# A change to a kernel

A Trainium2 kernel in raw Bass. Each change is traced through the code before it is run; then its result is given, and at the end why.

## The inputs

From the reference program:

~~~python
D_MODEL = 1024
BATCH = 1
SEQ = 256
DEPTH = 2
D_FF = 2816
DN_HEADS = 4
DN_HEAD_DIM = 128
DN_KEY_DIM = DN_HEADS * DN_HEAD_DIM
DN_VAL_DIM = DN_HEADS * DN_HEAD_DIM
DN_CONV = 4
DN_CHUNK = 64
CV_CHANNELS = 512
CV_KERNEL = 31
MLA_HEADS = 4
MLA_Q_LORA = 384
MLA_KV_LORA = 256
MLA_NOPE = 128
MLA_ROPE = 64
MLA_V = 128
ATTN_BLOCK = 128
ROPE_THETA = 10000.0
N_BRANCHES = 3
DEEPNORM_ALPHA = (2 * DEPTH) ** 0.25
DEEPNORM_BETA = (8 * DEPTH) ** -0.25
NORM_EPS = 1e-5
IN_SIZES = (DN_KEY_DIM, DN_KEY_DIM, DN_VAL_DIM, DN_VAL_DIM, DN_HEADS, DN_HEADS,
            2 * CV_CHANNELS, MLA_Q_LORA, MLA_KV_LORA, MLA_ROPE, N_BRANCHES * D_MODEL)
D_IN = sum(IN_SIZES)
N_MIXERS = 2
CONV_WIDTH = 3
ATTN_GROUPS = ((128, 1), (512, 4), (2048, 16))
N_GROUPS = len(ATTN_GROUPS)
HEADS_PER_GROUP = 5
HEAD_DIM = 64
ATTN_WIDTH = N_GROUPS * HEADS_PER_GROUP * HEAD_DIM
N_EXPERTS = 8
TOP_K = 2
D_FF_EXPERT = 2816
RMS_EPS = 1e-6
N_EVEN = (DEPTH + 1) // 2
N_ODD = DEPTH // 2
def setup_inputs(seed=0):
    out = dict(first_inputs(seed))
    for name, value in second_inputs(seed + 1).items():
        if name != "x":
            out[name + "_2"] = value
    return out
def setup_inputs(seed=0):
    import zlib
    import numpy as np
    out = dict(_drawn_inputs(seed))
    spreads = {}
    factors = {'b_gate': 8.0,
     'dn_a_log': 2.888,
     'dn_norm_w': 18.223,
     'cv_glu_b': 7.794,
     'cv_dw_b': 6.033,
     'cv_ln_g': 8.0,
     'cv_ln_b': 8.0,
     'cv_b_pw2': 4.579,
     'mla_q_norm_w': 8.0,
     'mla_kv_norm_w': 8.0}
    for name, (base, spread) in spreads.items():
        noise = np.random.default_rng([zlib.crc32(name.encode()), seed]).standard_normal(out[name].shape)
        drawn = base * np.exp(spread * noise) if base else spread * noise
        out[name] = jnp.asarray(drawn.astype(out[name].dtype))
    for name, factor in factors.items():
        out[name] = (out[name] * factor).astype(out[name].dtype)
    return out
~~~

## The kernel

This version passes the check below. Parts that the changes do not touch are left out, as marked.

~~~python
from contextlib import ExitStack
import numpy as np
import concourse.bass as bass
from concourse import mybir
F32 = mybir.dt.float32
F32R = mybir.dt.float32r
I32 = mybir.dt.int32
ALU = mybir.AluOpType
ACT = mybir.ActivationFunctionType
AX = mybir.AxisListType
P = 128
SEQ, D, DEPTH = 256, 1024, 2
TT = SEQ // P
# ... lines 14 to 16 left out
FB = FSTEP // P
# ... lines 18 to 37 left out
ITEMS = 16
# ... lines 39 to 116 left out
def build(nc, a, out):
    with ExitStack() as ctx:
# ... lines 119 to 139 left out
        mod_sum = sb("mod_sum", [P, 3 * D])
        H = sb("H", [P, TT, D])
        ht_at = nc.sbuf_base
        HT = sb("HT", [P, KD, SEQ])
        ffn_tmp = sb("ffn_tmp", [P, 2 * FB * SEQ])
# ... lines 145 to 171 left out
        arena = sb("arena", [P, 21552])
# ... lines 173 to 179 left out
        banks = ctx.enter_context(nc.psum_tensor("banks", [P, 8, 512], F32))
        acc = banks[:, 0:4, :].rearrange("p (t n) c -> p t (n c)", t=TT)
        act_t = v3(ffn_tmp, FB * SEQ, FB, SEQ)
# ... lines 183 to 194 left out
        def expert_tile(name, rest=False):
            dims = expert_shape(name)
            if name == "d5":
                return v3(mod_rest if rest else mod_sum, 1024, *dims)
# ... lines 199 to 231 left out
        z_tok = v3(mod_sum, 2048, TT, HEADS * HD)
# ... lines 233 to 238 left out
        cv_acc = v3(ffn_tmp, 0, CB, SEQ)
        merged = v3(mod_sum, 0, KD, SEQ)
        branch = v3(ffn_tmp, 0, 2, SEQ)
# ... lines 242 to 271 left out
        a_t = v3(mod_sum, 0, 2, AW)
        a_t2 = v3(mod_unit, 0, 2, AW)
        diag = v3(mod_unit, 0, KD, P)
        experts_sum = v3(arena, 2048, TT, D)
# ... lines 276 to 279 left out
        item_hot, item_tmp = v3(mod_sum, 0, ITEMS, NE), v3(mod_sum, 128, ITEMS, NE)
        item_slot, item_gate = v3(mod_sum, 256, TT, ITEMS), v3(mod_sum, 288, TT, ITEMS)
        item_expert, item_pass = mod_sum[:, 320:336], mod_sum[:, 360:376]
        passes, first_item, end_item = mod_sum[:, 336:344], mod_sum[:, 344:352], mod_sum[:, 352:360]
        count_up = mod_sum[:, 384:512]
        token_rank = v3(mod_sum, 512, TT, NE)
        counts, more = mod_sum[:, 528:536], mod_sum[:, 536:544]
        plan = mod_sum[:, 544:544 + ITEMS + 1].bitcast(I32)
        gate_row = row_g
# ... lines 289 to 318 left out
        mod_summed, mod_col_done = sem("mod_summed"), sem("mod_col_done")
        panel_in = [sem("panel0_in"), sem("panel1_in")]
        norm_in, param_in = sem("norm_in"), sem("param_in")
        var_ready, std_ready, norm_done = sem("var_ready"), sem("std_ready"), sem("norm_done")
# ... lines 323 to 353 left out
        diag_ready, grow_done, grow_ready, conv_ready = sem("diag_ready"), sem("grow_done"), sem("grow_ready"), sem("conv_ready")
# ... lines 355 to 362 left out
        slots_taken, scattered, sum_done = sem("slots_taken"), sem("scattered"), sem("sum_done")
# ... lines 364 to 376 left out
        def expert_done(i, name, before=False):
            return i * E_LOADS + load_number(name) + 1 - (E_LOADS if before else 0)
        def expert_half(i, name, h, before=False):
# ... lines 380 to 409 left out
        def _(sp):
            def row(ap):
                return ap.to_broadcast([P, ap.shape[-1]])
            def columns(s):
                return slice(s * FSTEP, (s + 1) * FSTEP) if isinstance(s, int) else bass.ds(s * FSTEP, FSTEP)
# ... lines 415 to 420 left out
            def down_load(down, n, s):
                sp.wait_ge(down_low, n + s + 1)
                blocks = slice(s * FB, (s + 1) * FB) if isinstance(s, int) else bass.ds(s * FB, FB)
                sp.dma_start(down_w[:], down[:, blocks, :]).then_inc(down_in, 16)
            def ffn_loads(gate, up, down, n, mod=None, extra=None):
                def mod_load(s):
                    if mod is not None:
                        source, m = mod
# ... lines 429 to 448 left out
            def of_layer(name, l):
                w = a[name][bass.ds(l, 1)]
# ... lines 451 to 480 left out
            def panel_load(pieces, parity, l=None, use_name=None):
                at = 0
                for name, r0, nr, c0, cols in pieces:
                    k = -(-nr // P)
                    src = a[name][bass.ds(l, 1), r0:r0 + nr, c0:c0 + cols] if l is not None else a[name][0:1, r0:r0 + nr, c0:c0 + cols]
# ... lines 486 to 497 left out
            def split_load(pieces, use, l):
                name, r0, nr, c0, cols = pieces[0]
                src = a[name][bass.ds(l, 1), r0:r0 + nr, c0:c0 + cols].rearrange("o (k p) n -> p (o k) n", p=P)
# ... lines 501 to 524 left out
            def norm_loads(which, l):
                sp.dma_start(row_g[:], row(a[which + "_g"][bass.ds(l, 1), :])).then_inc(norm_in, 16)
                sp.dma_start(row_b[:], row(a[which + "_b"][bass.ds(l, 1), :])).then_inc(norm_in, 16)
            def param_loads(l):
                def to(at, n, name, pat, **kw):
                    sp.dma_start(rows[at:at + n, 0, :], a[name][bass.ds(l, 1)].rearrange(pat, **kw)).then_inc(param_in, 16)
# ... lines 531 to 539 left out
                sp.dma_start(rows[0:TAPS * CB, 1, :],
                             a["cv_dw_w"][bass.ds(l, 1)].rearrange("o j (b p) -> (o j b) p", p=P)).then_inc(param_in, 16)
                sp.dma_start(norm_row[:], row(a["dn_norm_w"][bass.ds(l, 1), :])).then_inc(param_in, 16)
                sp.dma_start(head_rows[:, 0:HEADS], row(a["dn_a_log"][bass.ds(l, 1), :])).then_inc(param_in, 16)
                sp.dma_start(head_rows[:, HEADS:], row(a["dn_dt_bias"][bass.ds(l, 1), :])).then_inc(param_in, 16)
            sp.dma_start(H[:], a["x"][0].rearrange("(t p) d -> p t d", p=P)).then_inc(setup_in, 16)
# ... lines 546 to 553 left out
            for l in range(DEPTH):
                n = l * FFN_LAYER
                mod = a["mod_w_2"][bass.ds(l, 1)]
# ... lines 557 to 559 left out
                ffn_loads(of_layer("ffn1_w_gate", l), of_layer("ffn1_w_up", l), of_layer("ffn1_w_down", l), n,
                          (mod[:, 0].rearrange("o (k p) n -> p (o k) n", p=P), l * 2), first_extra)
# ... lines 562 to 570 left out
                ffn_loads(of_layer("ffn2_w_gate", l), of_layer("ffn2_w_up", l), of_layer("ffn2_w_down", l), n + NS,
                          (mod[:, 1].rearrange("o (k p) n -> p (o k) n", p=P), l * 2 + 1), lambda: norm_loads("ln3", l))
# ... lines 573 to 590 left out
            last_item = sp.value_load(plan[0:1, ITEMS:ITEMS + 1], min_val=3, max_val=ITEMS - 2)
            def expert(i):
                e = sp.value_load(plan[0:1, i:i + 1] if isinstance(i, int) else plan[0:1, bass.ds(i, 1)], min_val=0, max_val=NE - 1)
                return [a[name][0, bass.ds(e, 1)].rearrange("o (k p) n -> p (o k) n", p=P)
# ... lines 595 to 604 left out
            with sp.Fori(0, last_item) as i:
# ... lines 606 to 612 left out
            sources = expert(last_item)
            for name in E_ORDER[:15] + ["d5"]:
                expert_fetch(last_item, name, sources)
            sp.wait_ge(norm_done, (DEPTH * LN_LAYER + 1) * TT)
            sp.dma_start(row_b[:], row(a["final_g_2"].rearrange("(o d) -> o d", o=1))).then_inc(norm_in, 16)
            for t in range(TT):
                sp.wait_ge(out_ready, 1 + DEPTH * LN_LAYER + t + 1)
                sp.dma_start(out[0, t * P:(t + 1) * P, :], H[:, t, :]).then_inc(stored, 16)
# ... lines 621 to 794 left out
        def expert_turn_pe(pe, s, step):
            pe.wait_ge(unit_ready, step + 2)
            for f in range(expert_cols(s) // P):
                last = turn(banks[:, 3, f * P:(f + 1) * P], ffn_tmp[:, E_WIDTH + f * P:E_WIDTH + (f + 1) * P])
# ... lines 799 to 821 left out
        def expert_pe(pe, i, final=False):
# ... lines 823 to 829 left out
            expert_turn_pe(pe, 0, at)
            expert_up_pe(pe, i, 1, at + 2)
            expert_down_pe(pe, i, 0, at)
            for s in range(2, E_STEPS):
                expert_gate_pe(pe, i, s, at + s + 1)
                expert_turn_pe(pe, s - 1, at + s - 1)
                expert_up_pe(pe, i, s, at + s + 1)
                if s == E_STEPS - 2 and not final:
                    gather_pe(pe, i + 1)
                expert_down_pe(pe, i, s - 1, at + s - 1)
            expert_turn_pe(pe, E_STEPS - 1, at + E_STEPS - 1)
            if not final:
                pe.wait_ge(x_low, (i + 1 + FFNS) * 2 + 2)
                expert_gate_pe(pe, i, 0, at + E_STEPS + 1)
            expert_down_pe(pe, i, E_STEPS - 1, at + E_STEPS - 1, 2 if final else 0)
            if not final:
                expert_up_pe(pe, i, 0, at + E_STEPS + 1)
            pe.wait_ge(slots_split, DEPTH + i + 1)
            pe.wait_ge(weigh_taken, LOWS_END + i + 1)
            if not final:
                pe.wait_ge(x_ready, SECOND_END[1] + i + 2)
            for t in range(TT):
                for c in range(2):
                    bank = banks[:, (2, 6)[t] + c, :]
                    mm(bank, weighT[:, t, :], slot_out[:, c * 512:(c + 1) * 512], start=True, stop=False)
                    last = mm(bank.rearrange("p (a b) -> p a b", a=4), weighT[:, t, :], slot_rest(c), start=False, stop=True)
                last.then_inc(scattered, 1)
        def spin(bank, n):
            for _ in range(n):
                mm(banks[:, bank, :], ident[:], level[:, 0:4, :].rearrange("p i c -> p (i c)"), start=True, stop=True)
        def mod_pe(pe, m, columns, blocks=range(24)):
            pe.wait_ge(mod_summed, m + 1)
            for i, b in enumerate(blocks):
                last = mm(columns[:, i:i + 1], mod_sum[:, b * P:(b + 1) * P], ones[:, 0:1], start=True, stop=True)
            return last
        def turn_h(pe, done, fill=0, mod=None):
            for t in range(TT):
# ... lines 867 to 873 stand in the diff
                    if t == 1 and half == 0:
                        pe.wait_ge(norm_half, done // 2 + 1)
                    elif t == 1:
                        pe.wait_ge(norm_done, done + 2)
                    for j in range(4):
                        b = 4 * half + j
# ... lines 880 to 886 stand in the diff
            act.wait_ge(done, n + s + 1)
            for half in halves(tile):
                act_fn(weights[0][:, half, :], tile[:, half, :], ACT.Copy).then_inc(high, 1)
        def halves(tile):
            k = tile.shape[1] // 2
            return slice(0, k), slice(k, 2 * k)
        def gate_act(act, n, s):
            panel_high(act, n, s, gate_in, gate_done, gate_w, gate_parts, gate_high)
        def up_act(act, n, s):
            panel_high(act, n, s, up_in, up_done, up_w, up_parts, up_high)
        def down_act(act, n, s):
            panel_high(act, n, s, down_in, down_done, down_w, down_parts, down_high)
        def turned_tile(t):
            bank = (6, 4)[t]
            return banks[:, bank:bank + 2, :].rearrange("p h (j c) -> p (h j) c", j=4)
        def turned_act(act, before):
            act.wait_ge(turned, before + 2)
            act_fn(x_parts[0][:, :, 0:P], turned_tile(0), ACT.Copy).then_inc(x_high, 1)
            for half, done in ((slice(0, 4), x_half), (slice(4, 8), x_high)):
                act.wait_ge(turned, before + 2 + half.stop // 4)
                act_fn(x_parts[0][:, half, P:], turned_tile(1)[:, half, :], ACT.Copy).then_inc(done, 1)
        def x_high_act(act, x=x_parts, width=SEQ):
            for half in halves(HT):
                act_fn(x[0][:, half, :], HT[:, half, 0:width], ACT.Copy).then_inc(x_high, 1)
        def silu_act(act, n, s, width, bank=4):
            act.wait_ge(gate_done, n + s + 2)
            act.wait_ge(unit_ready, n + s + 1)
            act_fn(ffn_tmp[:, 0:width], banks[:, bank, 0:width], ACT.Silu).then_inc(silu_done, 1)
        def rest_act(act, dst, bank):
            act_fn(v3(ffn_tmp, dst, FB, SEQ), banks[:, bank:bank + FB, SEQ:], ACT.Copy).then_inc(rest_copied, 1)
        def ffn_act(act, n, last_down=last_down_parts):
            def step(s, first=False, final=False):
                if final or first:
                    silu_act(act, n, s, FB * SEQ, FIRST_BANK if first else 4)
                else:
                    act.wait_ge(gate_done, n + s + 2)
                    act.wait_ge(unit_ready, n + s + 1)
# ... lines 924 to 926 left out
                else:
                    gate_act(act, n, s + 1)
                    if not first:
                        act.wait_ge(gate_added, wide_steps(n, s) + 1)
                        act_fn(ffn_tmp[:, 0:FB * SEQ], ffn_tmp[:, 0:FB * SEQ], ACT.Silu).then_inc(silu_done, 1)
# ... lines 932 to 954 left out
        def expert_silu_act(act, i, s, step, width):
            act.wait_ge(expert_used, expert_half(i, f"g{s}", 1))
            act.wait_ge(unit_ready, step + 1)
            act_fn(ffn_tmp[:, 0:width], banks[:, 4, 0:width], ACT.Silu).then_inc(silu_done, 1)
# ... lines 959 to 992 left out
        def mod_act(act, m, columns):
            act.wait_ge(mod_col_done, m + 1)
            act_fn(mod_col[:, bass.ds(m * 24, columns.shape[1])], columns, ACT.Copy)
        def std_act(act, m, eps, tiles=range(TT)):
            for t in tiles:
                act.wait_ge(var_ready, m * TT - TT + t + 1)
# ... lines 999 to 1004 left out
        tt, ts, stt = nc.vector.tensor_tensor, nc.vector.tensor_scalar, nc.vector.scalar_tensor_tensor
# ... lines 1006 to 1009 left out
        def mod_vec(dve, m, j, cols):
            dve.wait_ge(mod_in, (m * MOD_UNITS + j) * 16 + 16)
            ts(mod_sum[:, cols], mod_w[:, 0, :], misc_col[:, 0:1], None, ALU.mult)
            for k in range(1, KD):
                dve.drain()
                stt(mod_sum[:, cols], mod_w[:, k, :], misc_col[:, k:k + 1], mod_sum[:, cols], ALU.mult, ALU.add)
# ... lines 1016 to 1041 left out
        def unit_vec(dve, n, s, width):
            dve.wait_ge(silu_done, n + s + 2)
            dve.wait_ge(up_done, n + s + 2)
            tt(v3(ffn_tmp, FB * SEQ, width), ffn_tmp[:, 0:width], banks[:, 6, 0:width], ALU.mult).then_inc(unit_ready, 1)
        def add_rest(dst, bank):
            half = v3(ffn_tmp, dst, FB, SEQ)
# ... lines 1048 to 1051 left out
        def unit_wide_vec(dve, n, s):
# ... lines 1053 to 1056 left out
            tt(act_t, v3(ffn_tmp, 0, FB, SEQ), act_t, ALU.mult).then_inc(unit_ready, 1)
        def ffn_vec(dve, n, m=None, last_down=last_down_parts):
            def step(s, final=False):
# ... lines 1060 to 1062 left out
                if m is not None and not final:
                    mod_vec(dve, m, s + 1, bass.ds(s * MOD_COLS + MOD_COLS, MOD_COLS))
# ... lines 1065 to 1090 left out
            with dve.Fori(1, NS - 1) as s:
                step(s)
            step(NS - 1, True)
        def expert_low_vec(dve, i, name, skipped=0, which=(0, 1)):
            tile, rest, high = expert_tile(name), expert_tile(name, True), expert_high(name)
            for h in which:
                half = halves(tile)[h]
                dve.wait_ge(expert_hi, (E_AT + expert_done(i, name)) * 2 - 1 + h)
                tt(rest[:, half, :], tile[:, half, :], high[:, half, :].bitcast(F32), ALU.subtract).then_inc(expert_lo, 1 if h else 1 + skipped)
        def expert_unit_vec(dve, i, s, step, width):
            dve.wait_ge(silu_done, step + 2)
            dve.wait_ge(expert_used, expert_half(i, f"u{s}", 1))
            tt(ffn_tmp[:, E_WIDTH:E_WIDTH + width], ffn_tmp[:, 0:width], banks[:, 5, 0:width], ALU.mult).then_inc(unit_ready, 1)
        def expert_rest_vec(dve, s, step):
            blocks = expert_cols(s) // P
            dve.wait_ge(unit_high, step + 1)
            tt(slot_unit_parts[1][:, 0:blocks, :], banks[:, 3, 0:blocks * P].rearrange("p (f c) -> p f c", f=blocks),
               slot_unit_parts[0][:, 0:blocks, :].bitcast(F32), ALU.subtract).then_inc(act_ready, 1)
        def expert_vec(dve, i, last=False):
            at = E_AT + i * E_STEPS
            expert_low_vec(dve, i, "u1")
            for s in range(1, E_STEPS - 1):
                expert_rest_vec(dve, s - 1, at + s - 1)
                if s == 1:
                    expert_low_vec(dve, i, "d0")
                expert_low_vec(dve, i, f"g{s + 1}")
                expert_unit_vec(dve, i, s, at + s, expert_cols(s))
                expert_low_vec(dve, i, f"u{s + 1}")
                expert_low_vec(dve, i, f"d{s}")
            final = E_STEPS - 1
            expert_rest_vec(dve, final - 1, at + final - 1)
            if not last:
                expert_low_vec(dve, i, "g0", which=(0,))
            expert_unit_vec(dve, i, final, at + final, expert_cols(final))
            if not last:
                x_low_vec(dve, i + FFNS + 1, slot_x_parts, P)
                expert_low_vec(dve, i, "g0", which=(1,))
# ... lines 1128 to 1133 stand in the diff
                slots_vec(dve, i)
                expert_low_vec(dve, i + 1, "g1")
                expert_unit_vec(dve, i, 0, at + E_STEPS, E_WIDTH)
        def slots_vec(dve, i):
            for c in range(2):
                dve.wait_ge(slots_taken, USED_END + i * 2 + c + 1)
                last = tt(slot_rest(c), banks[:, c, :].rearrange("p (a b) -> p a b", a=4),
                          slot_out[:, c * 512:(c + 1) * 512].bitcast(F32).rearrange("p (a b) -> p a b", a=4), ALU.subtract)
            last.then_inc(slots_split, 1)
        def layer_norm(dve, m, scale, whole):
            for t in range(TT):
                if t == 0:
                    dve.wait_ge(tile_done, m)
                else:
                    dve.wait_ge(*whole)
                stt(H[:, t, :], H[:, t, :], scale, acc[:, t, :], ALU.mult, ALU.add)
                dve.drain()
                for half in range(2):
                    nc.vector.bn_stats(stats[:, t, half, :], H[:, t, half * 512:(half + 1) * 512])
                dve.drain()
                nc.vector.bn_aggr(moments[:, t, :], stats[:, t, :, :])
                dve.drain().then_inc(var_ready, 1)
                dve.wait_ge(norm_in, m * 32)
                stt(H[:, t, :], H[:, t, :], moments[:, t, 0:1], row_g[:], ALU.subtract, ALU.mult)
                dve.wait_ge(std_ready, m * TT - TT + t + 1)
                nc.vector.reciprocal(spread[:, t, 1:2], spread[:, t, 0:1])
                dve.drain()
                if t == 0:
                    stt(H[:, t, :], H[:, t, :], spread[:, t, 1:2], row_b[:], ALU.mult, ALU.add).then_inc(norm_done, 1)
                else:
                    stt(H[:, t, 0:512], H[:, t, 0:512], spread[:, t, 1:2], row_b[:, 0:512], ALU.mult, ALU.add).then_inc(norm_half, 1)
                    stt(H[:, t, 512:D], H[:, t, 512:D], spread[:, t, 1:2], row_b[:, 512:D], ALU.mult, ALU.add).then_inc(norm_done, 1)
        def mixer_pe(pe, l):
            def panel_ready(use):
                pe.wait_ge(panel_in[use % 2], l * LANDED_LAYER[use % 2] + landed(use))
                return panel[use % 2]
            def pair_bank(i):
# ... lines 1171 to 1187 left out
            def turn_tile(t, bank):
                pe.wait_ge(norm_done, l * 6 + 2 + t + 1)
                for half in range(2):
                    for j in range(4):
                        b = 4 * half + j
                        last = turn(banks[:, bank + half, j * P:(j + 1) * P], H[:, t, b * P:(b + 1) * P])
# ... lines 1194 to 1202 left out
            mod_pe(pe, l * 2, banks[:, 5, 256:264], range(16, 24))
# ... lines 1204 to 1239 left out
            mod_pe(pe, l * 2, banks[:, 5, 0:16], range(16)).then_inc(mod_col_done, 1)
# ... lines 1241 to 1485 left out
        def param_act(act, l):
            act.wait_ge(param_turned, l + 1)
            act_fn(pcol[:, 0:ROWS], banks[:, 5, 0:ROWS], ACT.Copy)
            act_fn(mod_col[:, bass.ds(l * 48 + 16, 8)], banks[:, 5, 256:264], ACT.Copy)
# ... lines 1490 to 1699 left out
        def mixer_vec(dve, l):
# ... lines 1701 to 1722 left out
            for part_ in (PI_A, PI_B, PI_C):
                dve.drain()
                stt(angle, turns, -part_, angle, ALU.mult, ALU.add)
# ... lines 1726 to 1728 left out
            ts(turns, other, float(np.pi), -TWO_PI, ALU.is_gt, ALU.mult)
            dve.drain()
            tt(other, other, turns, ALU.add)
            dve.drain()
            ts(arena[:, 0:2 * P], arena[:, 0:2 * P], PI_SAFE, -PI_SAFE, ALU.min, ALU.max)
            dve.drain().then_inc(rope_ready, 2)
            nc.vector.memset(raw[:, :, 0:4], 0.0)
            low(1, 6)
            dve.drain()
            dve.wait_ge(param_ready, l + 1)
            dve.wait_ge(pair_taken, l * 23 + 6)
            for j in range(4):
                for b in range(12):
                    w = pcol[:, ROW_CONV + 12 * j + b:ROW_CONV + 12 * j + b + 1]
                    if j == 0:
                        ts(conv[:, b, :], raw[:, b, 1:1 + SEQ], w, None, ALU.mult)
                    else:
                        stt(conv[:, b, :], raw[:, b, 1 + j:1 + j + SEQ], w, conv[:, b, :], ALU.mult, ALU.add)
                if j < 3:
                    low(6 + j, 7 + j)
                    dve.drain()
            dve.drain().then_inc(qkv_conv, 1)
            low(9, 10)
            dve.wait_ge(pair_taken, l * 23 + 10)
            tt(glu_pad[:, :, 32:32 + SEQ], glu_a, glu_s, ALU.mult)
            def taps(first, last):
                for j in range(first, last):
                    dve.drain()
                    for b in range(CB):
                        w = dwcol[:, CB * j + b:CB * j + b + 1]
                        src = glu_pad[:, b, 2 + j:2 + j + SEQ]
                        if j == 0:
                            ts(cv_acc[:, b, :], src, w, pcol[:, ROW_DWB + b:ROW_DWB + b + 1], ALU.mult, ALU.add)
                        else:
                            stt(cv_acc[:, b, :], src, w, cv_acc[:, b, :], ALU.mult, ALU.add)
            low(10, 11)
            taps(0, 3)
# ... lines 1766 to 1772 stand in the diff
            dve.drain()
            ts(soft_n, soft_x, -1.0, None, ALU.mult)
            dve.drain()
# ... lines 1776 to 1781 stand in the diff
            dve.drain()
            tt(soft_x, soft_x, soft_n, ALU.add)
            dve.drain()
            for t in range(TT):
                tt(log_g[:, 4 * t:4 * t + 4], soft_x[:, 4 * t:4 * t + 4], neg_a, ALU.mult)
            dve.wait_ge(tok_std, l + 1)
            nc.vector.reciprocal(tok_scale, tok_sum)
            dve.drain()
            for i in range(4):
                dst = (q_tok if i < 2 else k_tok)[:, i % 2, :, :]
                last = tt(dst, banks[:, i, :].rearrange("p (h c) -> p h c", h=HEADS), wide(tok_scale[:, 4 * i:4 * i + 4], HEADS, HD), ALU.mult)
            last.then_inc(tok_scaled, 1)
            low(14, 16)
            dve.wait_ge(v_done, l + 1)
            nc.vector.tensor_copy(g_wide.rearrange("p t h c -> p (t h) c"), wide(log_g, TT * HEADS, P)).then_inc(decay_in, 1)
# ... lines 1797 to 1803 stand in the diff
            nc.vector.tensor_copy(small[:, 16:48], banks[:, 0, 0:32]).then_inc(cum_taken, 1)
            dve.drain()
            for t in range(TT):
                for h in range(HEADS):
                    row = banks[:, 2 + t, h * P:(h + 1) * P]
                    col = cum[:, 4 * t + h:4 * t + h + 1]
                    ts(lower[:, t, h, :], row, col, 0.0, ALU.subtract, ALU.max)
                    ts(qk[:, t, h, :], row, col, 0.0, ALU.subtract, ALU.min)
            tt(dec_scale, total, cum, ALU.subtract)
            dve.drain().then_inc(clamp_ready, 1)
            low(18, 19)
            dve.wait_ge(decay_ready, l + 1)
            tt(lower.rearrange("p t h c -> p (t h) c"), lower.rearrange("p t h c -> p (t h) c"),
               one(strict[:]).to_broadcast([P, TT * HEADS, P]), ALU.mult)
            tt(qk.rearrange("p t h c -> p (t h) c"), qk.rearrange("p t h c -> p (t h) c"),
               one(prefix[:]).to_broadcast([P, TT * HEADS, P]), ALU.mult)
            dve.wait_ge(e_row_ready, l + 1)
            tt(k_scale, beta, cum_e, ALU.mult)
            dve.drain()
            k8 = k_tok.rearrange("p t h c -> p (t h) c")
            tt(k_beta.rearrange("p t h c -> p (t h) c"), k8, wide(k_scale, TT * HEADS, HD), ALU.mult)
            tt(k_dec.rearrange("p t h c -> p (t h) c"), k8, wide(dec_scale, TT * HEADS, HD), ALU.mult)
            dve.wait_ge(back_copied, l * 2 + 1)
            for t in range(TT):
                stt(e_row[:, t, :, :], e_row[:, t, :, :], DN_SCALE, qT[:, :, t * P:(t + 1) * P], ALU.mult, ALU.mult)
            low(19, 21)
            dve.wait_ge(kk_done, l + 1)
            for t in range(TT):
                for h in range(HEADS):
                    stt(lower[:, t, h, :], banks[:, t, h * P:(h + 1) * P], beta[:, 4 * t + h:4 * t + h + 1], lower[:, t, h, :], ALU.mult, ALU.mult)
            for t in range(TT):
                f = qk[:, t, :, :].rearrange("p h c -> p (h c)")
                stt(f, banks[:, 2 + t, :], DN_SCALE, f, ALU.mult, ALU.mult)
            dve.drain()
            def part_vec(i):
                tt(part.rearrange("p t h c -> p (t h) c"), lower.rearrange("p t h c -> p (t h) c"),
                   level[:, i + 1:i + 2, :].to_broadcast([P, TT * HEADS, P]), ALU.mult).then_inc(part_ready, 1)
            inv8 = inv.rearrange("p t h c -> p (t h) c")
# ... lines 1842 to 1859 left out
            taps(17, 22)
            for i in range(5):
# ... lines 1862 to 1873 left out
                if i < 4:
                    taps((22, 25, 29, 30)[i], (25, 29, 30, TAPS)[i])
# ... lines 1876 to 1904 left out
            def cv_merge(j):
                dve.wait_ge(y_done, l * 12 + j + 1)
                for half in range(2):
                    b = 2 * j + half
                    last = stt(merged[:, b, :], banks[:, 4 + j, half * SEQ:(half + 1) * SEQ], pcol[:, ROW_PW + b:ROW_PW + b + 1],
                               HT[:, b, :], ALU.add, ALU.mult)
                last.then_inc(y_merged, 1)
            for c in range(4):
# ... lines 1913 to 1919 left out
                if c < 3:
# ... lines 1921 to 1923 left out
                    else:
                        for h in range(HEADS):
                            last = stt(states[c % 2][:, h, :], states[(c + 1) % 2][:, h, :], chunk_e[:, 4 * c + h:4 * c + h + 1], banks[:, 2, h * HD:(h + 1) * HD],
# ... lines 1927 to 2028 left out
        def _(pe):
# ... lines 2030 to 2037 left out
            for l in range(DEPTH):
                n = l * FFN_LAYER
                turn_h(pe, l * 6, mod=l * 2 - 1 if l else None)
# ... lines 2041 to 2044 left out
                spin(0, 1)
                ffn_pe(pe, n + NS, l * 2 + 1, LAST_DOWN[l])
            pe.wait_ge(norm_done, DEPTH * 6 + 1)
            mod_pe(pe, 2 * DEPTH - 1, banks[:, 0, 0:24]).then_inc(mod_col_done, 1)
            def norm_pe(j):
                for t in range(TT):
                    if t == 1:
                        spin(1, NORM_SPINS[j])
# ... lines 2053 to 2092 left out
            pe.wait_ge(grow_ready, 1)
# ... lines 2094 to 2108 left out
                for k in range(KD):
                    last = mm(banks[:, 4 + t, 0:PANEL], HT[:, k, t * P:(t + 1) * P], tile[:, k, :], start=k == 0, stop=k == KD - 1)
                last.then_inc(pair_done, 1)
            pe.wait_ge(mix_low, DEPTH + 2)
            for use in SECOND_ROWS:
                i = 2 * (use - 8)
                cols = SECOND_PANELS[use][1][0][4]
                if i >= 4:
                    pe.wait_ge(pair_taken, TAKEN + 8 + i - 2)
                for h in range(2):
                    weights = second_half_ready(2 * SECOND_SPLITS.index(use) + h)
                    for t in range(TT):
                        for j in range(4):
                            k = 4 * h + j
                            last = split_mm(banks[:, 4 + (i + t) % 4, 0:cols], [v[:, k, t * P:(t + 1) * P] for v in second_x_parts],
                                            [w[:, j, :] for w in weights], k == 0, k == KD - 1)
                        if h == 1:
                            last.then_inc(pair_done, 1)
                    if h == 0:
                        last.then_inc(half_used, 1)
            pe.wait_ge(pair_taken, TAKEN + 8 + 12)
            for t in range(TT):
                pe.wait_ge(a_rotated, t + 1)
                for q in range(8):
                    for half in range(2):
                        b = 2 * (q // 2) + half
                        n = min(P, AW - b * P)
                        c = (q % 2) * AW + b * P
                        last = turn(banks[0:n, q, half * SEQ + t * P:half * SEQ + (t + 1) * P], a_rot[:, t, c:c + n])
                    if t == TT - 1:
                        last.then_inc(a_turned, 1)
            for h in range(AH):
                if h >= 8:
                    pe.wait_ge(a_masked, h - 7)
                else:
                    pe.wait_ge(a_qk_ready, h // 2 + 1)
                    pe.wait_ge(a_k_ready, TT + h // 2 + 1)
                r, b = slice((h % 2) * AD, (h % 2 + 1) * AD), h // 2
# ... lines 2147 to 2153 stand in the diff
                    pe.wait_ge(a_exp, h + 1)
                    if h >= 4:
                        pe.wait_ge(a_pT_ready, h - 3)
                    for i in range(3):
                        last = turn(banks[:, 4 + h % 4, i * P:(i + 1) * P], a_s[:, h, i * P:(i + 1) * P])
                    last.then_inc(a_pT_done, 1)
                if h:
                    g = h - 1
                    pe.wait_ge(a_pT_ready, g + 1)
                    c = (g % 8) * AD
                    v = a_v[:, :, g * AD:(g + 1) * AD]
                    mm(banks[:, g // 8, c:c + AD], a_pT[:, g, 0, :], v[:, 0, :], start=True, stop=True)
                    mm(banks[:, 2 + g // 8, c:c + AD], a_pT[:, g, 1, :], v[:, 0, :], start=True, stop=False)
                    last = mm(banks[:, 2 + g // 8, c:c + AD], a_pT[:, g, 2, :], v[:, 1, :], start=False, stop=True)
            last.then_inc(a_o_done, 1)
            for t in range(TT):
                pe.wait_ge(a_o_ready, t + 1)
                for q in range(4):
                    for half in range(2):
                        b = 2 * q + half
                        n = min(P, AW - b * P)
                        last = turn(banks[0:n, 4 + q, half * SEQ + t * P:half * SEQ + (t + 1) * P], a_o[:, t, b * P:b * P + n])
                    if t == TT - 1:
                        last.then_inc(a_oT_done, 1)
            pe.wait_ge(a_oT_ready, 4)
            tiles = [v3(panel_ready(14 + i), 0, 4, D) for i in range(2)]
            for t in range(TT):
                for k in range(KD):
                    n = min(P, AW - k * P)
                    for c in range(2):
                        last = mm(banks[:, 2 * t + c, :], a_oT[0:n, k, t * P:(t + 1) * P], tiles[k // 4][0:n, k % 4, c * 512:(c + 1) * 512],
                                  start=k == 0, stop=k == KD - 1)
                last.then_inc((tile_done, mix_done)[t], 1)
            norm_pe(3)
            for t in range(TT):
                for k in range(KD):
                    last = mm(banks[:, 6, t * NE:(t + 1) * NE], HT[:, k, t * P:(t + 1) * P], router[:, k, :], start=k == 0, stop=k == KD - 1)
            last.then_inc(route_done, 1)
            spin(5, 3)
# ... lines 2193 to 2200 left out
            spin(5, 10)
            pe.wait_ge(plan_ready, 1)
            last_item = pe.value_load(plan[0:1, ITEMS:ITEMS + 1], min_val=3, max_val=ITEMS - 2)
# ... lines 2204 to 2207 left out
            with pe.Fori(0, last_item) as i:
                expert_pe(pe, i)
            expert_pe(pe, last_item, True)
        @block.scalar
        def _(act):
# ... lines 2213 to 2239 left out
            def rms_act(j, tiles=range(TT)):
                for t in tiles:
                    if j == 0:
                        act.wait_ge(norm_done, 2 * NORMS + t + 1)
                    else:
                        act.wait_ge(var_ready, (NORMS + j) * TT + t + 1)
                    act_fn(rms_square[j], H[:, t, :], ACT.Square, accum_out=moments[:, t, 1:2])
                    act.drain()
                    act_fn(spread[:, t, 0:1], moments[:, t, 1:2], ACT.Sqrt, scale=1.0 / D, bias=RMS_EPS).then_inc(std_ready, 1)
            def grow_act(j):
                act.wait_ge(grow_done, j + 1)
                for i in range(2):
                    last = act_fn(gate_row[:, i * 512:(i + 1) * 512], banks[:, 2 + i, :], ACT.Copy)
                last.then_inc(grow_ready, 1)
# ... lines 2254 to 2372 left out
            last_item = act.value_load(plan[0:1, ITEMS:ITEMS + 1], min_val=3, max_val=ITEMS - 2)
# ... lines 2374 to 2382 left out
            with act.Fori(0, last_item) as i:
                expert_act(act, i, weigh_act, gathered_act, slots_act)
            expert_act(act, last_item, weigh_act, gathered_act, slots_act, True)
            rms_act(4)
        @block.vector
        def _(dve):
# ... lines 2389 to 2397 left out
            def norm_start(j):
                tt(mod_col[:, 24 * j:24 * j + 24], mod_col[:, 24 * j:24 * j + 24], mod_bias[:, 24 * j:24 * j + 24], ALU.add)
                dve.drain()
                stt(mod_scale, mod_col[:, 24 * j + 8:24 * j + 16], 1.0, mod_bias[:, 96 + 8 * j:104 + 8 * j], ALU.add, ALU.mult)
# ... lines 2402 to 2404 left out
            for l in range(DEPTH):
# ... lines 2406 to 2409 left out
                if l:
                    dve.wait_ge(mod_col_done, l * 2)
# ... lines 2412 to 2423 left out
            def norm_tile(j, t):
# ... lines 2425 to 2427 left out
                ts(normed[j][:, t, :], H[:, t, :], spread[:, t, 1:2], None, ALU.mult).then_inc(norm_done, 1)
# ... lines 2429 to 2436 left out
            def residual_start(j):
                dve.wait_ge(grow_ready, j + 1)
                if j + 1 < 4:
                    norm_start(j + 1)
            def residual_tile(j, src, t):
                tt(ffn_tmp[:], src[:, t, :], gate_row[:], ALU.mult)
                dve.drain()
                tt(H[:, t, :], H[:, t, :], ffn_tmp[:], ALU.add)
                dve.drain().then_inc(var_ready, 1)
            dve.drain().then_inc(var_ready, TT)
# ... lines 2447 to 2472 left out
            for i in range(4):
# ... lines 2474 to 2476 left out
                for j in range(3):
                    dve.drain()
                    for b in (2 * i, 2 * i + 1):
# ... lines 2480 to 2482 left out
                        else:
                            stt(conv_o[:, b, :], v_pad[:, b, 2 + j:2 + j + SEQ], w, conv_o[:, b, :], ALU.mult, ALU.add)
# ... lines 2485 to 2491 left out
            residual_start(0)
            gate_vec(dve, FFN2, 0)
            dve.wait_ge(tile_done, NORMS + 1)
            residual_tile(0, acc, 0)
            norm_tile(1, 0)
            dve.wait_ge(mix_done, DEPTH + 1)
            residual_tile(0, acc, 1)
# ... lines 2499 to 2505 left out
            residual_start(1)
            dve.wait_ge(tile_done, NORMS + 2)
            residual_tile(1, acc, 0)
            norm_tile(2, 0)
            dve.wait_ge(down_done, FFN2 + NS + 1)
            residual_tile(1, acc, 1)
# ... lines 2512 to 2587 left out
            residual_start(2)
            dve.wait_ge(tile_done, NORMS + 3)
            residual_tile(2, acc, 0)
            norm_tile(3, 0)
            dve.wait_ge(mix_done, DEPTH + 2)
            residual_tile(2, acc, 1)
# ... lines 2594 to 2597 left out
            nc.vector.memset(experts_sum, 0.0)
# ... lines 2599 to 2614 left out
            stt(r_rest, r_hot1, -3e38, r_log, ALU.mult, ALU.add)
# ... lines 2616 to 2630 left out
            stt(passes, counts, float(P), passes, ALU.is_gt, ALU.add)
# ... lines 2632 to 2639 left out
            def by_item(ap):
                return ap.rearrange("p (i o) -> p i o", o=1).to_broadcast([P, ITEMS, NE])
            def by_expert(ap):
                return ap.rearrange("p (o e) -> p o e", o=1).to_broadcast([P, ITEMS, NE])
# ... lines 2644 to 2648 left out
            tt(item_tmp, by_item(count_up[:, 0:ITEMS]), by_expert(end_item), ALU.is_gt)
# ... lines 2650 to 2652 left out
            ts(plan[:, 0:ITEMS], item_expert, float(NE - 1), None, ALU.min)
            ts(plan[:, ITEMS:], end_item[:, NE - 1:], -1.0, None, ALU.add)
# ... lines 2655 to 2660 left out
            tt(item_pass, count_up[:, 0:ITEMS], item_pass, ALU.subtract)
# ... lines 2662 to 2666 left out
            def weigh_vec(i):
                for t in range(TT):
                    last = ts(weigh[:, t, :], count_up, mod_sum[:, bass.ds(256 + t * ITEMS + i, 1)], None, ALU.is_equal)
                last.then_inc(weigh_ready, 1)
            def pick_vec(i):
                for t in range(TT):
                    last = ts(pick[:, t, :], count_up, mod_sum[:, bass.ds(256 + t * ITEMS + i, 1)], None, ALU.is_equal)
                last.then_inc(pick_ready, 1)
            dve.drain().then_inc(sum_done, 2)
            last_item = dve.value_load(plan[0:1, ITEMS:ITEMS + 1], min_val=3, max_val=ITEMS - 2)
            pick_vec(0)
            expert_low_vec(dve, -1, "g0")
            x_low_half(dve, FFNS, 0, slot_x_parts, P)
            dve.wait_ge(route_exp, 2)
            ts(r_w1, r_exp, 1.0, None, ALU.add)
            dve.drain()
            nc.vector.reciprocal(r_w1, r_w1)
            dve.drain()
            tt(r_exp, r_exp, r_w1, ALU.mult)
            tt(r_hot1, r_hot1, wide(r_w1, TT, NE), ALU.mult)
            dve.drain()
            tt(r_hot2, r_hot2, wide(r_exp, TT, NE), ALU.mult)
            dve.drain()
            tt(v3(small, 256, TT, NE), r_hot1, r_hot2, ALU.add)
            dve.drain()
            x_low_half(dve, FFNS, 1, slot_x_parts, P)
            expert_low_vec(dve, -1, "u0", 2)
            expert_low_vec(dve, 0, "g1", which=(0,))
            for t in range(TT):
                pick_expert(item_gate[:, t, :], route[:, t * NE:(t + 1) * NE])
                if t == 0:
                    expert_low_vec(dve, 0, "g1", which=(1,))
                    expert_unit_vec(dve, -1, 0, E_AT, E_WIDTH)
            weigh_vec(0)
            pick_vec(1)
            def sum_vec(i):
                for t in range(TT):
                    dve.wait_ge(scattered, i * 2 + t + 1)
                    b = (2, 6)[t]
                    stt(experts_sum[:, t, :], banks[:, b:b + 2, :].rearrange("p b c -> p (b c)"), mod_sum[:, bass.ds(288 + t * ITEMS + i, 1)],
                        experts_sum[:, t, :], ALU.mult, ALU.add).then_inc(sum_done, 1)
            with dve.Fori(0, last_item) as i:
                expert_vec(dve, i)
                sum_vec(i)
                weigh_vec(i + 1)
# ... lines 2712 to 2722 stand in the diff
                nc.vector.reciprocal(spread[:, t, 1:2], spread[:, t, 0:1])
                dve.drain()
                stt(H[:, t, :], H[:, t, :], spread[:, t, 1:2], row_b[:], ALU.mult, ALU.mult).then_inc(out_ready, 1)
_INS = ['x', 'positions', 'ln1_g', 'ln1_b', 'ffn1_w_gate', 'ffn1_w_up', 'ffn1_w_down', 'w_in', 'b_gate', 'dn_conv_w',
        'dn_a_log', 'dn_dt_bias', 'dn_norm_w', 'dn_w_o', 'cv_glu_b', 'cv_dw_w', 'cv_dw_b', 'cv_ln_g', 'cv_ln_b',
        'cv_w_pw2', 'cv_b_pw2', 'mla_q_norm_w', 'mla_w_uq', 'mla_kv_norm_w', 'mla_w_ukv', 'mla_w_o', 'w_out', 'ln2_g',
        'ln2_b', 'ffn2_w_gate', 'ffn2_w_up', 'ffn2_w_down', 'ln3_g', 'ln3_b', 'c_2', 'positions_2', 'mod_w_2',
        'mod_b_2', 'norm_g_2', 'conv_w_in_2', 'conv_w_2', 'conv_w_out_2', 'ffn_w_gate_2', 'ffn_w_up_2', 'ffn_w_down_2',
        'attn_w_qkv_2', 'attn_w_o_2', 'router_w_2', 'moe_w_gate_2', 'moe_w_up_2', 'moe_w_down_2', 'final_g_2']
def kernel(**inputs):
    import numpy as _np
    import concourse.bacc as _bacc
    from concourse import mybir as _mybir
    from concourse.bass_utils import run_bass_kernel_spmd as _run
    nc = _bacc.Bacc("TRN2", target_bir_lowering=False, num_devices=1)
    arrays, args = {}, {}
    for name in _INS:
        v = _np.ascontiguousarray(inputs[name])
        arrays[f"in_{name}_dram"] = v
        args[name] = nc.dram_tensor(f"in_{name}_dram", v.shape, _mybir.dt.from_np(v.dtype), kind="ExternalInput").ap()
    out = nc.dram_tensor("out_0_dram", (1, SEQ, D), F32, kind="ExternalOutput").ap()
    build(nc, args, out)
    r = _run(nc, [arrays], core_ids=[0])
    return r.results[0]["out_0_dram"]
~~~

## The check

Each version is built for the chip and then run in the instruction-level simulator with its race detector on. The run must end, and the outputs must be finite and agree with the reference within bounds. A version can fail by a data race, a semaphore race, a deadlock, NaN or inf, wrong values, a read of memory that it has not written, or a refusal by the build. The simulator fills memory that was never written with NaN and refuses most reads of bytes that still belong to an earlier tile.

## Change 1, to the kernel above

~~~diff
--- before.py
+++ after.py
@@ -867,7 +867,7 @@
                 if t == 1 and fill:
                     spin(5, fill)
                 if t == 1 and mod is not None:
-                    mod_pe(pe, mod, banks[:, 0, 0:12], range(12))
+                    mod_pe(pe, mod, banks[:, 0, 0:18], range(18))
                 if t == 0:
                     pe.wait_ge(norm_done, done + 1)
                 for half in range(2):
@@ -880,7 +880,7 @@
                         last = turn(banks[:, (6, 4)[t] + half, j * P:(j + 1) * P], H[:, t, b * P:(b + 1) * P])
                     last.then_inc(turned, 1)
             if mod is not None:
-                mod_pe(pe, mod, banks[:, 0, 12:24], range(12, 24)).then_inc(mod_col_done, 1)
+                mod_pe(pe, mod, banks[:, 0, 18:24], range(18, 24)).then_inc(mod_col_done, 1)
         act_fn = nc.scalar.activation
         def panel_high(act, n, s, landed_, done, tile, weights, high):
             act.wait_ge(landed_, (n + s) * 16 + 16)
@@ -1128,6 +1128,9 @@
             expert_low_vec(dve, i, f"d{final}", 2 if last else 0)
             expert_rest_vec(dve, final, at + final)
             if last:
+                dve.wait_ge(grow_ready, 4)
+                for t in range(TT):
+                    tt(experts_sum[:, t, :], experts_sum[:, t, :], gate_row[:], ALU.mult)
                 slots_vec(dve, i)
             else:
                 expert_low_vec(dve, i, "u0")
@@ -1766,7 +1769,6 @@
             low(11, 12)
             taps(3, 11)
             low(12, 14)
-            taps(11, 13)
             dve.wait_ge(lora_taken, l + 1)
             for t in range(TT):
                 tt(soft_x[:, 4 * t:4 * t + 4], logits[:, t, 0:HEADS], head_rows[:, HEADS:], ALU.add)
@@ -1776,6 +1778,7 @@
             tt(soft_n, soft_n, soft_x, ALU.min).then_inc(soft_ready, 1)
             dve.wait_ge(tok_sq, l + 1)
             nc.vector.tensor_reduce(tok_sum, qk_sq.rearrange("p a h c -> p (a h) c"), AX.X, ALU.add).then_inc(tok_var, 1)
+            taps(11, 12)
             dve.wait_ge(gate_log, l + 1)
             ts(soft_x, soft_x, 0.0, None, ALU.max)
             ts(neg_a, neg_a, -1.0, None, ALU.mult)
@@ -1797,7 +1800,7 @@
             dve.wait_ge(v_copied, l + 1)
             tt(v_beta.rearrange("p t h c -> p (t h) c"), v_beta.rearrange("p t h c -> p (t h) c"), wide(beta, TT * HEADS, HD), ALU.mult)
             low(16, 17)
-            taps(13, 15)
+            taps(12, 15)
             low(17, 18)
             taps(15, 17)
             dve.wait_ge(cum_done, l + 1)
@@ -2147,7 +2150,7 @@
                 mm(banks[:, h % 8, 0:P], a_qT[r, b, 0:P], a_kT[r, b, 0:P], start=True, stop=True)
                 mm(banks[:, h % 8, P:3 * P], a_qT[r, b, P:], a_kT[r, b, :], start=True, stop=True).then_inc(a_scored, 1)
             pe.wait_ge(a_masked, 8)
-            spin(7, 7)
+            spin(7, 4)
             pe.wait_ge(a_masked, AH)
             for h in range(AH + 1):
                 if h < AH:
@@ -2712,11 +2715,18 @@
                 pick_vec(i + 2)
                 dve.drain()
             expert_vec(dve, last_item, True)
-            sum_vec(last_item)
-            dve.drain()
-            residual_start(3)
-            for t in range(TT):
-                residual_tile(3, experts_sum, t)
+            dve.drain()
+            for t in range(TT):
+                tt(H[:, t, :], H[:, t, :], experts_sum[:, t, :], ALU.add)
+            dve.drain()
+            for t in range(TT):
+                b = (2, 6)[t]
+                dve.wait_ge(scattered, last_item * 2 + t + 1)
+                stt(ffn_tmp[:], banks[:, b:b + 2, :].rearrange("p b c -> p (b c)"), mod_sum[:, bass.ds(288 + t * ITEMS + last_item, 1)],
+                    gate_row[:], ALU.mult, ALU.mult)
+                dve.drain()
+                tt(H[:, t, :], H[:, t, :], ffn_tmp[:], ALU.add)
+                dve.drain().then_inc(var_ready, 1)
             dve.wait_ge(norm_in, NORMS * 32 + 16)
             for t in range(TT):
                 dve.wait_ge(std_ready, (NORMS + 4) * TT + t + 1)
~~~

### Trace

1. The diff, in order.
 - `turn_h`: the two `mod_pe` calls in bank 0 split 24 columns as 18 + 6, formerly 12 + 12.
 - `expert_vec`, last item: adds `dve.wait_ge(grow_ready, 4)` and two in-place multiplies of `experts_sum` by `gate_row`, before `slots_vec`.
 - `mixer_vec`: `taps(11, 13)` goes, `taps(11, 12)` comes after the `tok_var` reduce, and `taps(13, 15)` becomes `taps(12, 15)`.
 - Attention on TensorE: `spin(7, 7)` becomes `spin(7, 4)`.
 - Tail: `sum_vec(last_item)`, `residual_start(3)` and `residual_tile(3, ...)` are replaced by `H += experts_sum`, then a per-tile `stt` from banks 2-3 or 6-7 into `ffn_tmp`, an add into `H`, and `var_ready`.

2. `turn_h` split. `mod_pe` writes `columns[:, i:i + 1]` for `i, b in enumerate(blocks)`. The first call covers blocks 0..17 in bank 0 columns 0..17. The second has i = 0..5 with b = 18..23, in columns 18..23. Every column is written once and matches its block. `mod_sum[:, b * P:(b + 1) * P]` ends at 18*128 = 2304 and 24*128 = 3072, inside `3 * D` = 3072. Both calls wait `mod_summed >= m + 1`, so the six moved blocks are as ready as the first twelve.

3. Could the six earlier matmuls meet a reader of bank 0? The call sits at t == 1, after the t == 0 pass waited `norm_done >= done + 1`. That increment follows the read of `acc[:, 0]` in banks 0-1 by the vector engine. At this time `layer_norm` may read `acc[:, 1]`, banks 2-3. The reader of the columns, `mod_act`, waits `mod_col_done`, still incremented on the final matmul. Each matmul is a group of its own with `start=True`; the Trainium skill's PSUM page says this clears bits and not data, so earlier columns survive. Nothing is exposed here.

4. Taps coverage. Printed calls are now (0,3), (3,11), (11,12), (12,15), (15,17), (17,22), then 22-25, 25-29, 29-30, 30-TAPS. Tap 11 appears once and tap 12 once. Each tap begins with `dve.drain()`, so each read of `cv_acc` follows the preceding tap's write. `glu_pad`, `dwcol` and `ffn_tmp` stay live until the later taps anyway.

5. Removing `taps(11, 13)` also removes two drains between `low(12, 14)` and the soft chain. Did the soft chain need them? The first `tt(soft_x...)` reads `logits` and `head_rows`, guarded by the retained `lora_taken` wait. After it stand `dve.drain()`, `ts(soft_n, soft_x, -1.0...)`, `dve.drain()`, then the min with `soft_ready`. No operand there comes from the removed taps.

6. The inserted tap lies between the `tok_sum` reduce and the `gate_log` wait. It waits on no semaphore, and both `soft_ready` and `tok_var` are attached before it, so no other engine is starved. The following `ts(soft_x...)` and `ts(neg_a...)` keep their drain before `tt(soft_x, soft_x, soft_n)`. This ordering is closed by those printed drains.

7. `spin(7, 4)`. Bank 7 holds scores only for h = 7, since AH is 15 (3*5 heads) and h = 15 does not exist. `a_masked >= 8` covers h = 7 being consumed. Fewer matmuls with no increment change only time; `pe.wait_ge(a_masked, AH)` still stands.

8. The new `grow_ready` wait. Can it hang? The old tail met the same count through `residual_start(3)`, which waits j + 1 = 4. Could the fourth production come only after the last item? The TensorE block ends with `expert_pe(pe, last_item, True)`, so its fourth `grow_done` must be queued before that. ScalarE ends with `expert_act(..., True)` and `rms_act(4)`, so its grow copy stands no later than the expert turn. The exact call is left out; from those ends, no cycle through the vector engine is visible: ordinary expert work precedes, and `slots_vec` is needed only by the scatter.

9. Scaling `experts_sum`. Its last writer is `sum_vec(i)` for i = last_item - 1, followed in the loop body by `weigh_vec`, `pick_vec(i + 2)` and `dve.drain()`. `min_val=3` guarantees at least three trips. The multiply thus reads settled data. All printed users are on the vector engine. Before `H += experts_sum`, `slots_vec` and an explicit `dve.drain()` stand. Operands are SBUF F32 of width 1024, with `gate_row = row_g` also 1024 wide.

10. Arithmetic. Old: H + (S + p*g)*r, with S the earlier sum, p the PSUM tile, g the item gate and r the row. New: H + S*r, then + (p*g)*r. Algebraically equal; only F32 rounding differs. `residual_start(3)` would not call `norm_start`, since 3 + 1 < 4 is false, so nothing else is lost.

11. The `stt` operands: one PSUM input, a `[P, 1]` SBUF scalar at 288 + t*16 + last_item, and SBUF `gate_row`. At t = 1 with last_item 14 the index is 318, within the `item_gate` range 288..319. One PSUM tensor input is permitted by the skill's PSUM page. The output is 1024 wide, the width that `residual_tile` wrote to `ffn_tmp[:]` before.

12. `scattered` counts. The loop consumes 2 per item; the tail waits last_item*2 + 1 and + 2, exactly the former `sum_vec(last_item)` values. At t = 0 only banks 2-3 are read while TensorE may write 6-7, so different banks.

13. `ffn_tmp` is overwritten after scatter t = 0 now, not after both. TensorE's turns from `ffn_tmp` were issued before the scatter, and the Trainium skill's TensorE page says matmuls complete in program order, so they are finished. The silu results were consumed after the `silu_done` wait by this same engine. For t = 1, a drain separates the add's read from the next write.

14. Does the missing `sum_done` increment strand a waiter? Earlier supply is 2 plus 2 per looped item, which is what a scatter of the last item can require for bank release. No later item exists.

15. `var_ready` keeps one increment per tile, each after a drain. Now tile 0's increment may precede scatter t = 1. `rms_act(4)` then reads `H[:, 0]`, writes `rms_square[4]`, and could overlap reads of `weighT`, `slot_out`, `slot_rest` or `mod_sum`. The address of `rms_square[4]` is left out. It already ran beside vector-engine use of `ffn_tmp` and `experts_sum`, which shows only those are avoided. No printed line makes it overlap the scatter operands.

16. Early write of `H`. `rms_act(3)` read it before `norm_tile(3, t)`, which follows its `std_ready`; stores wait `out_ready`. No unordered reader appears.

17. The forecast is a pass. The riskiest new access is the tail `stt` into `ffn_tmp` with its earlier `var_ready`; `dve.wait_ge(scattered, last_item * 2 + t + 1)` closes its reads and the overwrite. The residual doubt is the unseen placement of `rms_square[4]`.

Verdict before the run: it passes the check (chance of passing: 85 in 100).

### Result

The version passed the check. It also gave the right result on a Trainium2 chip.

## Why change 1 passed

A near version failed with a data race:

~~~text
RaceCondition: Single-core race (core 0)
READ(arena) without proper synchronization with prior op WRITE(arena) which is DVE instruction #2688, but this READ is only synchronized with DVE instructions through #2687.
Prior Instruction I-16074 : DVE TensorTensor wait:S[grow_ready]>=4 out=[dt.float32@arena_set+2048:[[21552, 128], [1, 1024]]] in=[dt.float32@arena_set+2048:[[21552, 128], [1, 1024]], dt.float32@row_g_set:[[1024, 128], [1, 1024]]] op=AluOpType.mult 
Current Instruction I-16086 : DVE TensorTensor out=[dt.float32@H_set:[[2048, 128], [1, 1024]]] in=[dt.float32@H_set:[[2048, 128], [1, 1024]], dt.float32@arena_set+2048:[[21552, 128], [1, 1024]]] op=AluOpType.add 
~~~

From that version to this one:

~~~diff
--- before.py
+++ after.py
@@ -2716,4 +2716,5 @@
                 dve.drain()
             expert_vec(dve, last_item, True)
+            dve.drain()
             for t in range(TT):
                 tt(H[:, t, :], H[:, t, :], experts_sum[:, t, :], ALU.add)
~~~

The easiest place to break is the split of the last accumulation. The change scales `experts_sum` in place inside `expert_vec`, and the tail then reads it in `tt(H[:, t, :], H[:, t, :], experts_sum[:, t, :], ALU.add)`, on the same engine. Between them `slots_vec` has waits on `slots_taken` and two subtractions, but no drain. The `dve.drain()` right after `expert_vec(dve, last_item, True)` orders the writes before the reads.

The near version lacks only that line. I-16074 carries `S[grow_ready]>=4` and writes arena+2048, the first tile's multiply. I-16086 reads arena+2048 into the `H` add. The message says the read is synchronized only through #2687, while the write is #2688.

The rule comes from the message: a Vector read of an earlier Vector write needs completion ordering, and queue order or unrelated waits do not supply it. The Trainium skill's VectorE page likewise says the per-op flush does not make a same-engine read-after-write safe, but it measured that one intervening op removes the stale read. The t = 1 multiply and the two subtractions intervene here, so harm on a chip from the near version is unclear (not run).

Later, `dve.wait_ge(scattered, last_item * 2 + t + 1)` guards the PSUM reads, and drains guard `ffn_tmp` and `H`.

The trace in hindsight. The forecast was right. Step 9 decided it: it notes that `slots_vec` "and an explicit `dve.drain()` stand" before the `H` add. It does not say that `slots_vec` alone leaves the pair unordered, and step 17 ranks the tail `stt` into `ffn_tmp`, with its earlier `var_ready`, as riskiest instead. The count of 318 for the gate index, the 18 + 6 columns, the taps and the `scattered` values hold when recounted.

Step 8 rests on unprinted `grow_done` and `grow_act` calls, step 14 on unprinted `sum_done` waits, step 15 on the unprinted address of `rms_square`, and step 16 on the unprinted part of `norm_tile`. The pass settles these doubts for the simulator; the correct chip run agrees.

To carry over. When an in-place Vector update is moved ahead of a later Vector read of the same buffer, look for an explicit drain or a wait on that write between the two; intervening instructions and waits on other engines' semaphores did not satisfy the race detector here.
